# A change to a kernel

A Trainium2 kernel in Tile. Each change is traced through the code before it is run; then its result is given, and at the end why.

## The inputs

From the reference program:

~~~python
D_MODEL = 1024
BATCH = 1
SEQ = 1024
DEPTH = 1
PLE_DIM = 256
MIX_WIDTH = D_MODEL
POOL_WIDTH = MIX_WIDTH // 2
POOL_WINDOWS = (2, 4, 8, 16)
N_POOL_GROUPS = len(POOL_WINDOWS)
POOL_GROUP = POOL_WIDTH // N_POOL_GROUPS
HEAD_DIM = 64
ATTN_WIDTH = MIX_WIDTH - POOL_WIDTH
N_Q_HEADS = ATTN_WIDTH // HEAD_DIM
N_KV_HEADS = 2
GQA_GROUP = N_Q_HEADS // N_KV_HEADS
KV_WIDTH = N_KV_HEADS * HEAD_DIM
IN_WIDTH = POOL_WIDTH + ATTN_WIDTH + 2 * KV_WIDTH
WINDOW = 128
BLOCK = 128
D_FF = 4 * D_MODEL
LN_EPS = 1e-5
DEEPNORM_ALPHA = (2 * DEPTH) ** 0.25
DEEPNORM_BETA = (8 * DEPTH) ** -0.25
NEG_INF = -1e30
kernel_name = "hymba_pool_swa_deepnorm_layer"
_drawn_inputs = setup_inputs
def setup_inputs(seed: int = 0) -> dict:
    key = jax.random.key(seed)
    ks = jax.random.split(key, 16)
    f32 = jnp.float32
    def nrm(k, shape, std):
        return jax.random.normal(k, shape, f32) * std
    return {
        "x": nrm(ks[0], (BATCH, SEQ, D_MODEL), 1.0),
        "p": nrm(ks[1], (DEPTH, BATCH, SEQ, PLE_DIM), 1.0),
        "w_in": nrm(ks[2], (DEPTH, D_MODEL, IN_WIDTH), D_MODEL ** -0.5),
        "w_pool": nrm(ks[3], (DEPTH, N_POOL_GROUPS, POOL_GROUP, POOL_GROUP), POOL_GROUP ** -0.5),
        "pool_scale": 1.0 + nrm(ks[4], (DEPTH, POOL_WIDTH), 0.1),
        "attn_sinks": nrm(ks[5], (DEPTH, N_Q_HEADS), 0.5),
        "w_out": nrm(ks[6], (DEPTH, MIX_WIDTH, D_MODEL), MIX_WIDTH ** -0.5 * DEEPNORM_BETA),
        "ln1_g": 1.0 + nrm(ks[7], (DEPTH, D_MODEL), 0.05),
        "ln1_b": nrm(ks[8], (DEPTH, D_MODEL), 0.02),
        "w_ff1": nrm(ks[9], (DEPTH, D_MODEL, D_FF), D_MODEL ** -0.5),
        "w_ff2": nrm(ks[10], (DEPTH, D_FF, D_MODEL), D_FF ** -0.5 * DEEPNORM_BETA),
        "ln2_g": 1.0 + nrm(ks[11], (DEPTH, D_MODEL), 0.05),
        "ln2_b": nrm(ks[12], (DEPTH, D_MODEL), 0.02),
        "w_ple": nrm(ks[13], (DEPTH, PLE_DIM, D_MODEL), PLE_DIM ** -0.5),
        "w_ple_gate": nrm(ks[14], (DEPTH, D_MODEL, D_MODEL), D_MODEL ** -0.5),
        "b_ple_gate": nrm(ks[15], (DEPTH, D_MODEL), 0.02),
    }
def setup_inputs(seed=0):
    import zlib
    import numpy as np
    out = dict(_drawn_inputs(seed))
    spreads = {}
    factors = {'attn_sinks': 8.0, 'ln1_b': 3.163, 'ln2_b': 3.22, 'b_ple_gate': 8.0}
    for name, (base, spread) in spreads.items():
        noise = np.random.default_rng([zlib.crc32(name.encode()), seed]).standard_normal(out[name].shape)
        drawn = base * np.exp(spread * noise) if base else spread * noise
        out[name] = __import__('jax').numpy.asarray(drawn.astype(out[name].dtype))
    for name, factor in factors.items():
        out[name] = (out[name] * factor).astype(out[name].dtype)
    return out
~~~

## The kernel

This version passes the check below.

~~~python
import concourse.bass as bass
import concourse.tile as tile
from concourse import mybir
from concourse.masks import make_identity
from concourse._compat import with_exitstack
from contextlib import ExitStack
F32 = mybir.dt.float32
F32R = mybir.dt.float32r
AF = mybir.ActivationFunctionType
ALU = mybir.AluOpType
P = 128
D = 1024
S = 1024
HALF = 512
NT = S // P
NK = D // P
DFF = 4096
NPAIR = DFF // P // 2
NQUAD = NPAIR // 2
NH = 8
HD = 64
LN_EPS = 1e-5
ALPHA = 2.0 ** 0.25
WINDOWS = (2, 4, 8, 16)
PAD = 16
SLOPES = [2.0 ** -(h + 1) for h in range(NH)]
FIRST = ((2, 0, 1), (0, 0, 2), (1, 0, 2), (2, 1, 2), (0, 2, 4), (2, 2, 4), (1, 2, 4), (0, 4, 8), (2, 4, 6), (1, 4, 8), (2, 6, 8))
PRODUCTS = {
    1: (((0, 0, 1), (1, 1, 1)), ((0, 0, 1), (1, 1, 1)), ((0, 0, 1), (1, 1, 1))),
    2: (((1, 0, 1), (1, 1, 1)), ((0, 0, 1),), ((1, 0, 1), (1, 1, -1))),
    3: (((0, 0, 1),), ((0, 1, 1), (1, 1, -1)), ((0, 1, 1),)),
    4: (((1, 1, 1),), ((1, 0, 1), (0, 0, -1)), ((1, 0, 1),)),
    5: (((0, 0, 1), (0, 1, 1)), ((1, 1, 1),), ((0, 0, -1), (0, 1, 1))),
    6: (((1, 0, 1), (0, 0, -1)), ((0, 0, 1), (0, 1, 1)), ((1, 1, 1),)),
    7: (((0, 1, 1), (1, 1, -1)), ((1, 0, 1), (1, 1, 1)), ((0, 0, 1),)),
}
SEQUENCE = (1, 5, 4, 3, 7, 6, 2)
MERGE = {7: 4, 6: 3}
QORDER = (6, 7, 0, 1, 2, 3, 4, 5)
NKEEP = 2
STEPS = {
    "a11": ("11", "A", False),
    "s2": ("T2", "B", False),
    "s3": ("T3", "Y", False),
    "s1": ("T1", "Z", False),
    "a12": ("21", "A", True),
    "s4": ("22", "Z", True),
    "a22": ("T4", "Y", True),
}
BLOCK = {"a11": 0, "a12": 1, "a21": 2, "a22": 3}
NPRE = 8
AHEAD = 4
@with_exitstack
def layer(ctx, tc, xT, x, pT, w_in, w_pool, pscale, sinks, w_out, ln1, w1, w2, ln2, w_ple, w_gate, bgate, bias, rcount, out):
    nc = tc.nc
    PSUM = bass.MemoryType.PSUM
    cp = ctx.enter_context(tc.tile_pool(name="cp", bufs=1))
    sb = ctx.enter_context(tc.tile_pool(name="sb", bufs=1))
    uid = [0]
    def nm(s):
        uid[0] += 1
        return f"{s}_{uid[0]}"
    def big(shape, dt=F32R):
        return sb.tile(shape, dt, tag="c", bufs=6, name=nm("c"))
    def wt(shape, dt=F32R):
        return sb.tile(shape, dt, tag="w", bufs=2, name=nm("w"))
    def nat(shape, dt=F32):
        return sb.tile(shape, dt, tag="n", bufs=8, name=nm("n"))
    def stage(shape):
        return sb.tile(shape, F32, tag="st", bufs=2, name=nm("st"))
    def small(shape):
        return sb.tile(shape, F32, tag="sm", bufs=10, name=nm("sm"))
    def high(dst, src, scale=None):
        if scale is None:
            nc.scalar.copy(out=dst, in_=src)
        else:
            nc.scalar.mul(out=dst, in_=src, mul=scale)
    def low(eng, dst, src, hi):
        eng.tensor_tensor(out=dst, in0=src, in1=hi.bitcast(F32), op=ALU.subtract)
    def load_split(dst_h, dst_l, src, shape, eng, st=None):
        st = stage(shape) if st is None else st
        nc.sync.dma_start(out=st, in_=src)
        high(dst_h, st)
        low(eng, dst_l, st, dst_h)
    def mm3(o, ah, al, bh, bl, first, last, more=False):
        nc.tensor.matmul(o, ah, bh, start=first, stop=False, skip_group_check=more)
        nc.tensor.matmul(o, ah, bl, start=False, stop=False, skip_group_check=more)
        nc.tensor.matmul(o, al, bh, start=False, stop=last, skip_group_check=more)
    def add(o, a, b, op=ALU.add):
        nc.vector.tensor_tensor(out=o, in0=a, in1=b, op=op)
    ident = cp.tile([P, P], F32, name="ident")
    make_identity(nc, ident)
    mhalf = cp.tile([P, 1], F32, name="mhalf")
    nc.vector.memset(mhalf, -0.5)
    h_dram = [tc.dram_tile([P, D], F32, name=f"hd{n}") for n in range(NT)]
    f_dram = [tc.dram_tile([P, 2, 2, 2, HALF], F32, name=f"fd{q}") for q in range(NQUAD - NKEEP)]
    pa_ctx = ExitStack()
    pa = pa_ctx.enter_context(tc.tile_pool(name="pa", bufs=1))
    ps_ctx = ExitStack()
    ps = ps_ctx.enter_context(tc.tile_pool(name="ps", bufs=1, space=PSUM))
    def keep(shape, dt=F32R):
        return pa.tile(shape, dt, tag="k", bufs=3, name=nm("k"))
    def tmp(shape, dt=F32):
        return pa.tile(shape, dt, tag="tmp", bufs=1, name=nm("tmp"))
    def row(shape, dt=F32):
        return pa.tile(shape, dt, tag="h", bufs=6, name=nm("h"))
    def acc_ps():
        return ps.tile([P, HALF], F32, tag="mm", bufs=4, name=nm("mm"))
    def tr_ps():
        return ps.tile([P, 4, P], F32, tag="pt", bufs=2, name=nm("pt"))
    xs = [[big([P, 2, 4, HALF]) for _ in range(2)] for _ in range(2)]
    def load_x(t):
        for kp in range(4):
            d = xs[t][kp // 2][:, :, (kp % 2) * 2 : (kp % 2) * 2 + 2, :]
            load_split(d[:, 0], d[:, 1], xT[t, kp], None, nc.vector, nat([P, 2, HALF]))
    def z_mm(o, w, t, k):
        xk = xs[t][k // 4]
        mm3(o, w[:, 0, k, :], w[:, 1, k, :], xk[:, 0, k % 4, :], xk[:, 1, k % 4, :], k == 0, k == NK - 1)
    def z_tile(c, t):
        w = wt([P, 2, NK, P])
        load_split(w[:, 0], w[:, 1], w_in[c], [P, NK, P], nc.vector)
        o = acc_ps()
        for k in range(NK):
            z_mm(o, w, t, k)
        return o
    def z_first():
        w = [wt([P, 2, NK, P]) for _ in range(2)]
        raw = [stage([P, NK, P]) for _ in range(2)]
        xr = [nat([P, 2, HALF]) for _ in range(4)]
        def w_part(c, a, b):
            load_split(w[c][:, 0, a:b], w[c][:, 1, a:b], w_in[c, :, a:b], None, nc.vector, raw[c][:, a:b])
        def x_part(a, b):
            d = xs[0][a // 4][:, :, a % 4 : a % 4 + b - a, :]
            load_split(d[:, 0], d[:, 1], xT[0, a // 2, :, a % 2 : a % 2 + b - a, :], None, nc.vector, xr[a // 2][:, a % 2 : a % 2 + b - a])
        for c, a, b in FIRST:
            if c < 2:
                w_part(c, a, b)
            else:
                x_part(a, b)
        os = [acc_ps() for _ in range(2)]
        for k in range(NK):
            for c in range(2):
                z_mm(os[c], w[c], 0, k)
        return os
    KH = [None] * 2
    def keys(t, o):
        KH[t] = keep([P, 2, 2, HALF])
        for g in range(2):
            r = slice(g * HD, (g + 1) * HD)
            high(KH[t][0:HD, 0, g, :], o[r, :])
            high(KH[t][HD:P, 0, g, :], o[r, :])
            low(nc.vector, KH[t][0:HD, 1, g, :], o[r, :], KH[t][0:HD, 0, g, :])
            low(nc.vector, KH[t][HD:P, 1, g, :], o[r, :], KH[t][HD:P, 0, g, :])
    VV = [None]
    def values(t, o):
        if t == 0:
            VV[0] = keep([P, NT, 2, 2, HD])
        vt = row([P, HALF])
        nc.scalar.copy(out=vt, in_=o)
        pv = tr_ps()
        for b in range(4):
            nc.tensor.transpose(pv[:, b, :], vt[:, b * P : (b + 1) * P], ident)
        v4 = pv.rearrange("p b (g d) -> p b g d", g=2)
        dst = VV[0][:, 4 * t : 4 * t + 4]
        for g in range(2):
            high(dst[:, :, g, 0, :], v4[:, :, g, :])
            low(nc.vector, dst[:, :, g, 1, :], v4[:, :, g, :], dst[:, :, g, 0, :])
    QQ = [[None] * 4 for _ in range(2)]
    def queries(t, half):
        for j in (2 * half, 2 * half + 1):
            o = z_tile(2 + j, t)
            q = nat([P, 2, HALF], F32R)
            QQ[t][j] = q
            for i in range(2):
                r = slice(i * HD, (i + 1) * HD)
                sc = HD ** -0.5 / SLOPES[2 * j + i]
                high(q[0:HD, i, :], o[r, :], sc)
                nc.vector.scalar_tensor_tensor(
                    out=q[HD:P, i, :], in0=o[r, :], scalar=sc, in1=q[0:HD, i, :].bitcast(F32),
                    op0=ALU.mult, op1=ALU.subtract,
                )
    mixA = [None] * 2
    def attention(n):
        t, c = n // 4, (n % 4) * P
        yt = pa.tile([P, 4, P], F32, tag="y", bufs=2, name=nm("y"))
        lo = 0 if n else 1
        k0 = lo * P
        for g in range(2):
            e = pa.tile([P, 4, 2 * P + 1], F32, tag="e", bufs=2, name=nm("e"))
            st = small([P, 16])
            for j in range(2):
                s = ps.tile([P, 2, 2 * P], F32, tag="s", bufs=1, name=nm("s"))
                for i in range(2):
                    ql = QQ[t][2 * g + j][:, i, c : c + P]
                    if n % 4:
                        parts = [(slice(0, 2 * P), KH[t], c - P, 2 * P)]
                    elif n:
                        parts = [(slice(0, P), KH[t - 1], HALF - P, P), (slice(P, 2 * P), KH[t], c, P)]
                    else:
                        parts = [(slice(P, 2 * P), KH[t], c, P)]
                    for dst, kt, kk, kn in parts:
                        nc.tensor.matmul(s[:, i, dst], ql, kt[:, 0, g, kk : kk + kn], start=True, stop=False)
                        nc.tensor.matmul(s[:, i, dst], ql, kt[:, 1, g, kk : kk + kn], start=False, stop=True)
                for i in range(2):
                    h = 4 * g + 2 * j + i
                    nc.vector.tensor_tensor_reduce(
                        out=e[:, 2 * j + i, k0 : 2 * P], in0=s[:, i, k0 : 2 * P], in1=nd[:, k0 : 2 * P],
                        scale=SLOPES[h], scalar=sink_sb[:, h : h + 1], op0=ALU.add, op1=ALU.max,
                        accum_out=st[:, 2 * j + i : 2 * j + i + 1],
                    )
            nc.gpsimd.tensor_copy(out=e[:, :, 2 * P], in_=sink_sb[:, 4 * g : 4 * g + 4])
            nc.vector.tensor_scalar(out=st[:, 4:8], in0=st[:, 0:4], scalar1=-1.0, scalar2=None, op0=ALU.mult)
            for i in range(4):
                nc.scalar.activation(
                    out=e[:, i, k0 : 2 * P + 1], in_=e[:, i, k0 : 2 * P + 1], func=AF.Exp,
                    bias=st[:, 4 + i : 5 + i], scale=1.0, accum_out=st[:, 8 + i : 9 + i],
                )
            nc.vector.reciprocal(out=st[:, 12:16], in_=st[:, 8:12])
            for i in range(4):
                nc.vector.tensor_scalar(
                    out=e[:, i, k0 : 2 * P], in0=e[:, i, k0 : 2 * P], scalar1=st[:, 12 + i : 13 + i], scalar2=None, op0=ALU.mult
                )
            av = ps.tile([P, HALF], F32, tag="av", bufs=1, name=nm("av"))
            for kb in range(lo, 2):
                pt = tr_ps()
                for i in range(4):
                    nc.tensor.transpose(pt[:, i, :], e[:, i, kb * P : (kb + 1) * P], ident)
                pp = pa.tile([P, 2, 4, P], F32R, tag="pp", bufs=2, name=nm("pp"))
                high(pp[:, 0], pt)
                low(nc.vector, pp[:, 1], pt, pp[:, 0])
                blk = n - 1 + kb
                nc.tensor.matmul(av, VV[0][:, blk, g], pp[:, 0], start=(kb == lo), stop=False)
                nc.tensor.matmul(av, VV[0][:, blk, g], pp[:, 1], start=False, stop=(kb == 1))
            yl = pa.tile([P, HALF], F32, tag="yl", bufs=1, name=nm("yl"))
            nc.scalar.copy(out=yl[0:HD], in_=av[HD:P, :])
            nc.vector.tensor_tensor(
                out=yt[g * HD : (g + 1) * HD].rearrange("p a b -> p (a b)"), in0=av[0:HD, :], in1=yl[0:HD], op=ALU.add
            )
        if n % 4 == 0:
            mixA[t] = big([P, 2, 4, HALF])
        m = mixA[t]
        high(m[:, 0, :, c : c + P], yt)
        low(nc.gpsimd, m[:, 1, :, c : c + P], yt, m[:, 0, :, c : c + P])
    mixP = [None] * 2
    wp = pa.tile([P, 2, 4, P], F32R, name="wp")
    halo = pa.tile([P, 4, PAD], F32, name="halo")
    nc.gpsimd.memset(halo, 0.0)
    steps = [(gi, t) for t in range(2) for gi in (3, 2, 1, 0)]
    ahead = []
    def pooling(n):
        for _ in range(n):
            while steps and len(ahead) < 2:
                gi, t = steps.pop(0)
                ahead.append((gi, t, z_tile(6 + gi, t)))
            pool_group(*ahead.pop(0))
    def pool_group(gi, t, o):
        win = WINDOWS[gi]
        u = row([P, PAD + HALF])
        nc.gpsimd.tensor_copy(out=u[:, 0:PAD], in_=halo[:, gi, :])
        nc.scalar.copy(out=u[:, PAD:], in_=o)
        if t == 0:
            nc.gpsimd.tensor_copy(out=halo[:, gi, :], in_=u[:, HALF : HALF + PAD])
        sums = [row([P, PAD + HALF]) for _ in range(2)]
        cur, a, side = 1, u, 0
        while cur < win:
            d0 = 2 * cur - 1
            b = sums[side]
            nc.gpsimd.tensor_tensor(out=b[:, d0:], in0=a[:, d0:], in1=a[:, d0 - cur : PAD + HALF - cur], op=ALU.add)
            a, side, cur = b, 1 - side, 2 * cur
        dd = sums[side][:, PAD:]
        nc.vector.scalar_tensor_tensor(
            out=dd, in0=a[:, PAD:], scalar=1.0 / win, in1=u[:, PAD:], op0=ALU.mult, op1=ALU.subtract
        )
        if t == 0:
            f = win - 1
            nc.gpsimd.tensor_tensor(out=dd[:, 0:f], in0=a[:, PAD : PAD + f], in1=rc[:, 0:f], op=ALU.mult)
            nc.gpsimd.tensor_tensor(out=dd[:, 0:f], in0=dd[:, 0:f], in1=u[:, PAD : PAD + f], op=ALU.subtract)
        dT = tmp([P, 2, HALF], F32R)
        high(dT[:, 0], dd)
        low(nc.gpsimd, dT[:, 1], dd, dT[:, 0])
        y = acc_ps()
        mm3(y, wp[:, 0, gi, :], wp[:, 1, gi, :], dT[:, 0], dT[:, 1], True, True)
        if mixP[t] is None:
            mixP[t] = big([P, 2, 4, HALF])
        m = mixP[t]
        high(m[:, 0, gi, :], y, psc[:, gi : gi + 1])
        nc.vector.scalar_tensor_tensor(
            out=m[:, 1, gi, :], in0=y, scalar=psc[:, gi : gi + 1], in1=m[:, 0, gi, :].bitcast(F32),
            op0=ALU.mult, op1=ALU.subtract,
        )
    first = z_first()
    keys(0, first[0])
    sink_sb = pa.tile([P, NH], F32, name="sink_sb")
    nc.sync.dma_start(out=sink_sb, in_=sinks.partition_broadcast(P))
    psc = pa.tile([P, 4], F32, name="psc")
    nc.sync.dma_start(out=psc, in_=pscale)
    rc = pa.tile([P, PAD], F32, name="rc")
    nc.sync.dma_start(out=rc, in_=rcount.partition_broadcast(P))
    nd = pa.tile([P, 2 * P], F32, name="nd")
    nc.sync.dma_start(out=nd, in_=bias)
    values(0, first[1])
    hn = [None] * NT
    def layer_norm(y, gb, plus):
        st = small([P, 2, 6])
        for i in range(2):
            nc.vector.bn_stats(out=st[:, i, :], in_=y[:, i * HALF : (i + 1) * HALF])
        mv = small([P, 8])
        nc.vector.bn_aggr(out=mv[:, 0:2], in_=st.rearrange("p a b -> p (a b)"))
        v, r0, e, r, m = (mv[:, i : i + 1] for i in range(2, 7))
        nc.vector.tensor_scalar(out=v, in0=mv[:, 1:2], scalar1=LN_EPS, scalar2=None, op0=ALU.add)
        nc.gpsimd.tensor_tensor(out=r0, in0=v, in1=mhalf, op=ALU.pow)
        nc.vector.scalar_tensor_tensor(out=e, in0=r0, scalar=v, in1=r0, op0=ALU.mult, op1=ALU.mult)
        nc.vector.tensor_scalar(out=e, in0=e, scalar1=-0.5, scalar2=1.5, op0=ALU.mult, op1=ALU.add)
        nc.vector.tensor_tensor(out=r, in0=r0, in1=e, op=ALU.mult)
        nc.vector.tensor_scalar(out=m, in0=mv[:, 0:1], scalar1=-1.0, scalar2=None, op0=ALU.mult)
        nc.scalar.activation(out=y, in_=y, func=AF.Identity, bias=m, scale=1.0)
        nc.vector.scalar_tensor_tensor(out=y, in0=y, scalar=r, in1=gb[0], op0=ALU.mult, op1=ALU.mult)
        for i in range(2):
            cs = slice(i * HALF, (i + 1) * HALF)
            plus[i].tensor_tensor(out=y[:, cs], in0=y[:, cs], in1=gb[1][:, cs], op=ALU.add)
    def transposed(y, j, pt):
        for k in range(4):
            kt = 4 * j + k
            nc.tensor.transpose(pt[:, k, :], y[:, kt * P : (kt + 1) * P], ident)
        return pt
    def out_load(dst, dh, kk, st):
        load_split(dst[:, 0], dst[:, 1], w_out[dh, kk], None, nc.gpsimd, st)
    def out_mm(o, n, k, w):
        m = (mixP if k < 4 else mixA)[n // 4]
        c = (n % 4) * P
        mm3(o, m[:, 0, k % 4, c : c + P], m[:, 1, k % 4, c : c + P], w[:, 0, k % 2, :], w[:, 1, k % 2, :], k == 0, k == NK - 1)
    def residual(n, dh, o):
        v = hn[n][:, dh * HALF : (dh + 1) * HALF]
        nc.vector.scalar_tensor_tensor(out=v, in0=v, scalar=ALPHA, in1=o, op0=ALU.mult, op1=ALU.add)
    def out_left(t, staging):
        blocks = range(4 * t, 4 * t + 4)
        for n in blocks:
            hn[n] = nat([P, D])
            nc.sync.dma_start(out=hn[n], in_=x[n * P : (n + 1) * P, :])
        os = [acc_ps() for _ in blocks]
        for k in range(NK):
            if k % 2 == 0:
                w = wt([P, 2, 2, HALF])
                out_load(w, 0, k // 2, staging())
            for n in blocks:
                out_mm(os[n % 4], n, k, w)
        for n in blocks:
            residual(n, 0, os[n % 4])
    wo = []
    def out_right(n):
        o = acc_ps()
        for k in range(NK):
            out_mm(o, n, k, wo[k // 4][:, k // 2 % 2])
        residual(n, 1, o)
    queries(0, 0)
    load_x(1)
    queries(0, 1)
    for n in range(4):
        attention(n)
    queries(1, 0)
    load_split(wp[:, 0], wp[:, 1], w_pool, [P, 4, P], nc.gpsimd)
    pooling(1)
    keys(1, z_tile(0, 1))
    pooling(2)
    queries(1, 1)
    values(1, z_tile(1, 1))
    attention(4)
    pooling(1)
    attention(5)
    pooling(1)
    attention(6)
    pooling(3)
    attention(7)
    pa_ctx.close()
    p1 = ctx.enter_context(tc.tile_pool(name="p1", bufs=1, reuse_waits="tile"))
    def temp(shape=(P, HALF)):
        return p1.tile(list(shape), F32, tag="t", bufs=6, name=nm("t"))
    def part(shape=(P, 2, 4, P), dt=F32R):
        return p1.tile(list(shape), dt, tag="ws", bufs=6, name=nm("ws"))
    def wide(tag, shape, dt):
        return p1.tile(shape, dt, tag=tag, bufs=1, name=nm(tag))
    X = {}
    raw = [None] * 4
    def split_to(name, c, src, eng):
        cs = slice(c * P, (c + 1) * P)
        dh = X[name][:, 0, :, cs]
        high(dh, src)
        low(eng, X[name][:, 1, :, cs], src, dh)
    def tr_av():
        return ps.tile([P, 4, P], F32, tag="av", bufs=1, name=nm("av"))
    def norm1(n):
        t, c = n // 4, n % 4
        layer_norm(hn[n], gb1, (nc.gpsimd, nc.gpsimd))
        a = transposed(hn[n], 0, tr_ps())
        b = transposed(hn[n], 1, tr_av())
        if t == 0:
            raw[c] = nat([P, 2, 4, P])
            nc.scalar.copy(out=raw[c][:, 0], in_=a)
            split_to("11", c, a, nc.vector)
            nc.scalar.copy(out=raw[c][:, 1], in_=b)
            split_to("21", c, b, nc.vector)
        else:
            r12, t1, t2 = (temp((P, 4, P)) for _ in range(3))
            nc.scalar.copy(out=r12, in_=a)
            add(t1, a, raw[c][:, 0], ALU.subtract)
            add(t2, b, t1, ALU.subtract)
            split_to("22", c, b, nc.vector)
            add(r12, b, r12, ALU.subtract)
            split_to("T1", c, t1, nc.gpsimd)
            split_to("T2", c, t2, nc.gpsimd)
            split_to("T3", c, r12, nc.vector)
            nc.gpsimd.tensor_tensor(out=t2, in0=raw[c][:, 1], in1=t2, op=ALU.subtract)
            split_to("T4", c, t2, nc.gpsimd)
        nc.scalar.mul(out=hn[n], in_=hn[n], mul=ALPHA)
        nc.gpsimd.dma_start(out=h_dram[n], in_=hn[n])
    def w_split(src):
        s = part()
        high(s[:, 0], src)
        low(nc.vector, s[:, 1], src, s[:, 0])
        return s
    def prod(o, s, name, more=False):
        xb = X[name]
        for k in range(4):
            mm3(o, s[:, 0, k, :], s[:, 1, k, :], xb[:, 0, k, :], xb[:, 1, k, :], k == 0 and not more, k == 3, more)
    def relu2(dst, src):
        nc.scalar.activation(out=dst, in_=src, func=AF.Relu)
        nc.scalar.activation(out=dst, in_=dst, func=AF.Square)
    def early(p):
        r = wt([P, 2, 4, P], F32)
        nc.sync.dma_start(out=r, in_=w1[p, :, 0:2])
        s = [w_split(r[:, i]) for i in range(2)]
        o = acc_ps()
        prod(o, s[0], "11")
        nc.scalar.copy(out=pre[:, p], in_=o)
        def rest():
            prod(o, s[1], "21", True)
            v = temp()
            relu2(v, o)
            nc.gpsimd.dma_start(out=f_dram[p // 2][:, 0, 0, p % 2], in_=v)
        return rest
    out_left(0, lambda: stage([P, 2, HALF]))
    for j in range(2):
        w = big([P, 2, 2, 2, HALF])
        for i in range(2):
            out_load(w[:, i], 1, 2 * j + i, stage([P, 2, HALF]))
        wo.append(w)
    gb1 = [stage([P, D]) for _ in range(2)]
    for j in range(2):
        nc.sync.dma_start(out=gb1[j], in_=ln1[j].partition_broadcast(P))
    for n in range(4):
        out_right(n)
    X["11"], X["21"] = (big([P, 2, 4, HALF]) for _ in range(2))
    for n in range(4):
        norm1(n)
    out_left(1, lambda: part((P, 2, HALF), F32))
    for n in range(4, NT):
        out_right(n)
    pre = wide("pre", [P, NPRE, HALF], F32)
    X["22"] = wide("x7", [P, 2, 4, HALF], F32R)
    for name in ("T1", "T2", "T3", "T4"):
        X[name] = big([P, 2, 4, HALF])
    rest = early(0)
    for p in range(1, NPRE + 1):
        if p % 2 and p // 2 < 4:
            norm1(4 + p // 2)
        after = early(p) if p < NPRE else None
        rest()
        rest = after
    ps_ctx.close()
    pf = ctx.enter_context(tc.tile_pool(name="pf", bufs=1, space=PSUM, reuse_waits="tile"))
    def bank(shape=(P, HALF)):
        return pf.tile(list(shape), F32, tag="f", bufs=8, name=nm("f"))
    raws, sums = {}, {}
    def source(p, name):
        if p not in raws:
            raws[p] = wt([P, 4, 4, P], F32)
            nc.sync.dma_start(out=raws[p], in_=w1[p])
        r = raws[p]
        if name in BLOCK:
            return r[:, BLOCK[name]]
        if name == "s2":
            sums[p] = stage([P, 2, 4, P])
            add(sums[p][:, 0], r[:, 2], r[:, 3])
            add(sums[p][:, 1], sums[p][:, 0], r[:, 0], ALU.subtract)
        elif name == "s3":
            add(r[:, 2], r[:, 0], r[:, 2], ALU.subtract)
            return r[:, 2]
        elif name == "s4":
            add(sums[p][:, 1], r[:, 1], sums[p][:, 1], ALU.subtract)
        return sums[p][:, 0 if name == "s1" else 1]
    FF = {}
    def hidden_block(p, m, n, make):
        key = (p // 2, m, n)
        if key not in FF:
            FF[key] = nat([P, 2, HALF])
        dst = FF[key][:, p % 2, :]
        make(dst)
        if p % 2 and p // 2 < NQUAD - NKEEP:
            nc.gpsimd.dma_start(out=f_dram[p // 2][:, m, n], in_=FF[key])
    B, U = {}, {}
    def square_sum(u, o):
        def make(dst):
            add(dst, u, o)
            relu2(dst, dst)
        return make
    def square_sum_v(u, o):
        def make(dst):
            add(dst, u, o)
            nc.vector.scalar_tensor_tensor(out=dst, in0=dst, scalar=0.0, in1=dst, op0=ALU.max, op1=ALU.mult)
        return make
    def finish(p, name):
        if name == "a11":
            U[p, 1] = temp()
            nc.scalar.copy(out=U[p, 1], in_=B[p, "A"])
        elif name == "s2":
            U[p, 2] = temp()
            add(U[p, 2], pre[:, p] if p < NPRE else U[p, 1], B[p, "B"])
        elif name == "s3":
            U[p, 3] = temp()
            add(U[p, 3], U[p, 2], B[p, "Y"])
        elif name == "s1":
            hidden_block(p, 1, 1, square_sum(U[p, 3], B[p, "Z"]))
        elif name == "a12":
            hidden_block(p, 0, 0, lambda dst: relu2(dst, B[p, "A"]))
        elif name == "a22":
            hidden_block(p, 1, 0, square_sum(U[p, 2], B[p, "Y"]))
        else:
            hidden_block(p, 0, 1, square_sum_v(U[p, 2], B[p, "Z"]))
    order = []
    for p in range(NPAIR - 2):
        order += [(p, name) for name in STEPS if p >= NPRE or name not in ("a11", "a12")]
    for name in STEPS:
        order += [(p, name) for p in (NPAIR - 2, NPAIR - 1)]
    ready = {}
    for i in range(len(order) + AHEAD):
        if i < len(order):
            ready[i] = w_split(source(*order[i]))
        if i < AHEAD:
            continue
        p, name = order[i - AHEAD]
        xb, where, more = STEPS[name]
        if not more:
            B[p, where] = bank()
        prod(B[p, where], ready.pop(i - AHEAD), xb, more)
        finish(p, name)
    def incoming(shape=(P, 2, HALF)):
        return part(shape, F32)
    hidden = {}
    def hid(q, t, k):
        return hidden[q][:, k, t] if q in hidden else FF[q, k, t]
    SIGN = {1: ALU.add, -1: ALU.subtract}
    units = [(i, q) for i in SEQUENCE for q in QORDER]
    blocks, operands = {}, {}
    right = wide("x7", [P, 2, 2, 2, HALF], F32R)
    def fetch(u):
        i, q = units[u]
        tb = PRODUCTS[i][1]
        first = incoming()
        nc.sync.dma_start(out=first, in_=w2[q, tb[0][0], tb[0][1]])
        blocks[u] = [first]
        if len(tb) == 2:
            src = w2[q, tb[1][0], tb[1][1]]
            if tb[1][2] == 1:
                nc.gpsimd.dma_start(out=first, in_=src, accum_op=ALU.add)
            else:
                second = incoming()
                nc.sync.dma_start(out=second, in_=src)
                blocks[u].append(second)
    def split2(s, src):
        high(s[:, 0], src)
        low(nc.vector, s[:, 1], src, s[:, 0])
        return s
    def prepare(u):
        i, q = units[u]
        ta = PRODUCTS[i][0]
        a = hid(q, *ta[0][:2])
        if len(ta) == 2:
            sa = stage([P, 2, HALF])
            eng = nc.gpsimd if i in (6, 2) else nc.vector
            eng.tensor_tensor(out=sa, in0=a, in1=hid(q, *ta[1][:2]), op=SIGN[ta[1][2]])
            a = sa
        b = blocks[u]
        if len(b) == 2:
            add(b[0], b[0], b[1], ALU.subtract)
        operands[u] = split2(wt([P, 2, 2, HALF]), a), split2(right[:, u % 2], b[0])
    def multiply(u, banks):
        i, q = units[u]
        a, b = operands.pop(u)
        first, last, more = q == QORDER[0], q == QORDER[-1], i in MERGE
        for r in range(2):
            for c in range(4):
                cs = slice(c * P, (c + 1) * P)
                mm3(banks[c], a[:, 0, r, cs], a[:, 1, r, cs], b[:, 0, r, :], b[:, 1, r, :], first and r == 0 and not more, last and r == 1, more)
    acc = []
    def gather(i, c, bk):
        copies = {}
        for t, dh, sign in PRODUCTS[i][2]:
            n, cs = 4 * t + c, slice(dh * HALF, (dh + 1) * HALF)
            if i in (7, 6, 2):
                add(acc[n][:, cs], acc[n][:, cs], bk, SIGN[sign])
                continue
            if sign not in copies:
                copies[sign] = temp()
                high(copies[sign], bk, None if sign == 1 else -1.0)
            nc.gpsimd.dma_start(out=h_dram[n][:, cs], in_=copies[sign], accum_op=ALU.add)
    gates = {}
    def gate_load(j):
        if j == 0:
            gates["b"] = nat([P, D])
            nc.sync.dma_start(out=gates["b"], in_=bgate.partition_broadcast(P))
        w = gates[j] = big([P, 2, 2, D])
        src = w_gate[2 * j * P :] if j < 4 else (w_ple, pT)[j - 4]
        for k in range(2):
            load_split(w[:, 0, k], w[:, 1, k], src[k * P : (k + 1) * P, :], None, nc.vector, incoming((P, D)))
    def gate_in(n):
        h2 = wt([P, 2, NK, P])
        for j in range(2):
            pt = transposed(acc[n], j, bank((P, 4, P)))
            dh = h2[:, 0, 4 * j : 4 * j + 4, :]
            high(dh, pt)
            low(nc.vector, h2[:, 1, 4 * j : 4 * j + 4, :], pt, dh)
        return h2
    def norm2(n):
        layer_norm(acc[n], gb2, (nc.gpsimd, nc.vector))
    for u in range(3):
        fetch(u)
    prepare(0)
    banks_of, pending = {}, []
    for u, (i, q) in enumerate(units):
        k = QORDER.index(q)
        if u < NQUAD - NKEEP:
            hidden[u] = big([P, 2, 2, 2, HALF], F32)
            nc.sync.dma_start(out=hidden[u], in_=f_dram[u])
        if u + 3 < len(units):
            fetch(u + 3)
        if u + 1 < len(units):
            prepare(u + 1)
        if k == 0:
            banks_of[i] = banks_of[MERGE[i]] if i in MERGE else [bank() for _ in range(4)]
        if i == 2 and k == 7:
            h2s = [gate_in(0)]
        multiply(u, banks_of[i])
        if i != 2 or k >= 5:
            for _ in range(2):
                if pending:
                    pending.pop(0)()
        if k == 7:
            pending += [lambda c=c, i=i: gather(i, c, banks_of[i][c]) for c in range(4)]
        if i == 7 and k == 3:
            quarter = wide("pre", [P, 4, D], F32)
            for n in range(4):
                acc.append(quarter[:, n])
                nc.sync.dma_start(out=acc[n], in_=h_dram[n])
        if i == 6:
            if k == 0:
                gb2 = [incoming((P, D)) for _ in range(2)]
                for j in range(2):
                    nc.sync.dma_start(out=gb2[j], in_=ln2[j].partition_broadcast(P))
            if k in (2, 4, 6):
                norm2(k // 2 - 1)
        if i == 2:
            if k == 0:
                norm2(3)
            if k == 2:
                for n in range(4, NT):
                    acc.append(nat([P, D]))
                    nc.sync.dma_start(out=acc[n], in_=h_dram[n])
            if k >= 2:
                gate_load(k - 2)
    for piece in pending:
        piece()
    b3, wl, pTs = gates["b"], gates[4], gates[5]
    for n in range(4, NT):
        norm2(n)
    for n in range(NT):
        if n + 1 < NT:
            h2s.append(gate_in(n + 1))
        h2 = h2s[n]
        cols = [slice(0, HALF), slice(HALF, D)] if n < NT - 1 else [slice(0, HALF), slice(HALF, HALF + HALF // 2), slice(HALF + HALF // 2, D)]
        def ple(cs):
            o = bank()[:, 0 : cs.stop - cs.start]
            for k in range(2):
                pk = pTs[:, :, k, n * P : (n + 1) * P]
                mm3(o, pk[:, 0], pk[:, 1], wl[:, 0, k, cs], wl[:, 1, k, cs], k == 0, k == 1)
            return o
        def gate(cs):
            o = bank()[:, 0 : cs.stop - cs.start]
            for k in range(NK):
                w = gates[k // 2]
                mm3(o, h2[:, 0, k, :], h2[:, 1, k, :], w[:, 0, k % 2, cs], w[:, 1, k % 2, cs], k == 0, k == NK - 1)
            return o
        def result(cs, gt, pl):
            sg = temp()[:, 0 : cs.stop - cs.start]
            nc.vector.tensor_tensor(out=sg, in0=b3[:, cs], in1=gt, op=ALU.add)
            nc.scalar.activation(out=sg, in_=sg, func=AF.Sigmoid)
            nc.vector.tensor_tensor(out=sg, in0=sg, in1=pl, op=ALU.mult)
            nc.vector.tensor_tensor(out=sg, in0=sg, in1=acc[n][:, cs], op=ALU.add)
            nc.sync.dma_start(out=out[n * P : (n + 1) * P, cs], in_=sg)
        if n == 0:
            gts = [gate(cs) for cs in cols]
            for cs, gt in zip(cols, gts):
                result(cs, gt, ple(cs))
        else:
            for cs in cols:
                pl = ple(cs)
                result(cs, gate(cs), pl)
_NAMES = ["xT", "x", "pT", "w_in", "w_pool", "pscale", "sinks", "w_out", "ln1", "w1", "w2", "ln2", "w_ple", "w_gate", "bgate", "bias", "rcount"]
def _layout(x, p, w_in, w_pool, pool_scale, attn_sinks, w_out, ln1_g, ln1_b, w_ff1, w_ff2, ln2_g, ln2_b, w_ple, w_ple_gate, b_ple_gate):
    import numpy as np
    x, p, w_in, w_pool, w_out, w_ff1, w_ff2, w_ple, w_ple_gate = (np.asarray(a) for a in (x, p, w_in, w_pool, w_out, w_ff1, w_ff2, w_ple, w_ple_gate))
    xT = x[0].T.reshape(4, 2, P, 2, HALF).transpose(3, 0, 2, 1, 4)
    win = w_in[0].reshape(NK, P, 10, P).transpose(2, 1, 0, 3)[[8, 9, 4, 5, 6, 7, 0, 1, 2, 3]]
    wpool = w_pool[0].transpose(1, 0, 2)
    psc = np.asarray(pool_scale)[0].reshape(4, P).T
    rows = np.concatenate([np.arange(512)] + [512 + h * HD + np.arange(HD) for i in range(4) for h in (i, 4 + i)])
    wo = w_out[0][rows].reshape(4, 2, P, 2, HALF).transpose(3, 0, 2, 1, 4)
    w1 = w_ff1[0].reshape(2, 4, P, NPAIR, 2, P).transpose(3, 2, 4, 0, 1, 5).reshape(NPAIR, P, 4, 4, P)
    w2 = w_ff2[0].reshape(NQUAD, 2, 2, P, 2, HALF).transpose(0, 2, 4, 3, 1, 5)
    dist = np.arange(P)[:, None] + P - np.arange(2 * P)[None, :]
    band = (dist >= 0) & (dist < P)
    bias = np.where(band, -dist, -1e33).astype(np.float32)
    rcount = (1.0 / np.arange(1, PAD + 1)).astype(np.float32)
    return {
        "xT": xT, "x": x[0], "pT": p[0, 0].T, "w_in": win, "w_pool": wpool, "pscale": psc, "sinks": np.asarray(attn_sinks)[0],
        "w_out": wo, "ln1": np.stack([np.asarray(ln1_g)[0], np.asarray(ln1_b)[0]]), "w1": w1, "w2": w2,
        "ln2": np.stack([np.asarray(ln2_g)[0], np.asarray(ln2_b)[0]]), "w_ple": w_ple[0], "w_gate": w_ple_gate[0],
        "bgate": np.asarray(b_ple_gate)[0], "bias": bias, "rcount": rcount,
    }
def kernel(**inputs):
    import numpy as np
    import concourse.bacc as bacc
    from concourse.bass_utils import run_bass_kernel_spmd
    nc = bacc.Bacc("TRN2", target_bir_lowering=False, num_devices=1, dynamic_dma_scratch_size=1024)
    arrays, args = {}, []
    laid = _layout(**inputs)
    for name in _NAMES:
        a = np.ascontiguousarray(laid[name])
        arrays[f"in_{name}"] = a
        args.append(nc.dram_tensor(f"in_{name}", a.shape, mybir.dt.from_np(a.dtype), kind="ExternalInput").ap())
    out = nc.dram_tensor("out_0", (S, D), F32, kind="ExternalOutput").ap()
    with tile.TileContext(nc, schedule_with_timeline_sim=True) as tc:
        layer(tc, *args, out)
    r = run_bass_kernel_spmd(nc, [arrays], core_ids=[0])
    return r.results[0]["out_0"].reshape(1, S, D)
~~~

## The check

Each version is built for the chip and then run in the instruction-level simulator with its race detector on. The run must end, and the outputs must be finite and agree with the reference within bounds. A version can fail by a data race, a semaphore race, a deadlock, NaN or inf, wrong values, a read of memory that it has not written, or a refusal by the build. The simulator fills memory that was never written with NaN and refuses most reads of bytes that still belong to an earlier tile. Tile gives a tile its slot at its first write; tiles of one tag take their slots in the order in which the code first writes them, while other ready work may be reordered; a deadlock over slots is found when the kernel is built.

## Change 1, to the kernel above

~~~diff
--- before.py
+++ after.py
@@ -70,6 +70,10 @@
         return sb.tile(shape, F32, tag="st", bufs=2, name=nm("st"))
     def small(shape):
         return sb.tile(shape, F32, tag="sm", bufs=10, name=nm("sm"))
+    nat([P, D])
+    stage([P, D])
+    wt([P, 2, NK, P])
+    small([P, 16])
     def high(dst, src, scale=None):
         if scale is None:
             nc.scalar.copy(out=dst, in_=src)
@@ -450,9 +454,9 @@
     for n in range(4):
         out_right(n)
     X["11"], X["21"] = (big([P, 2, 4, HALF]) for _ in range(2))
+    out_left(1, lambda: part((P, 2, HALF), F32))
     for n in range(4):
         norm1(n)
-    out_left(1, lambda: part((P, 2, HALF), F32))
     for n in range(4, NT):
         out_right(n)
     pre = wide("pre", [P, NPRE, HALF], F32)
@@ -531,27 +535,10 @@
         order += [(p, name) for name in STEPS if p >= NPRE or name not in ("a11", "a12")]
     for name in STEPS:
         order += [(p, name) for p in (NPAIR - 2, NPAIR - 1)]
-    ready = {}
-    for i in range(len(order) + AHEAD):
-        if i < len(order):
-            ready[i] = w_split(source(*order[i]))
-        if i < AHEAD:
-            continue
-        p, name = order[i - AHEAD]
-        xb, where, more = STEPS[name]
-        if not more:
-            B[p, where] = bank()
-        prod(B[p, where], ready.pop(i - AHEAD), xb, more)
-        finish(p, name)
     def incoming(shape=(P, 2, HALF)):
         return part(shape, F32)
-    hidden = {}
-    def hid(q, t, k):
-        return hidden[q][:, k, t] if q in hidden else FF[q, k, t]
-    SIGN = {1: ALU.add, -1: ALU.subtract}
     units = [(i, q) for i in SEQUENCE for q in QORDER]
     blocks, operands = {}, {}
-    right = wide("x7", [P, 2, 2, 2, HALF], F32R)
     def fetch(u):
         i, q = units[u]
         tb = PRODUCTS[i][1]
@@ -566,6 +553,26 @@
                 second = incoming()
                 nc.sync.dma_start(out=second, in_=src)
                 blocks[u].append(second)
+    ready = {}
+    for i in range(len(order) + AHEAD):
+        if i == len(order) - 3:
+            fetch(0)
+            fetch(1)
+        if i < len(order):
+            ready[i] = w_split(source(*order[i]))
+        if i < AHEAD:
+            continue
+        p, name = order[i - AHEAD]
+        xb, where, more = STEPS[name]
+        if not more:
+            B[p, where] = bank()
+        prod(B[p, where], ready.pop(i - AHEAD), xb, more)
+        finish(p, name)
+    hidden = {}
+    def hid(q, t, k):
+        return hidden[q][:, k, t] if q in hidden else FF[q, k, t]
+    SIGN = {1: ALU.add, -1: ALU.subtract}
+    left, right = (wide(tag, [P, 2, 2, 2, HALF], F32R) for tag in ("pre", "x7"))
     def split2(s, src):
         high(s[:, 0], src)
         low(nc.vector, s[:, 1], src, s[:, 0])
@@ -582,7 +589,7 @@
         b = blocks[u]
         if len(b) == 2:
             add(b[0], b[0], b[1], ALU.subtract)
-        operands[u] = split2(wt([P, 2, 2, HALF]), a), split2(right[:, u % 2], b[0])
+        operands[u] = split2(left[:, u % 2], a), split2(right[:, u % 2], b[0])
     def multiply(u, banks):
         i, q = units[u]
         a, b = operands.pop(u)
@@ -596,7 +603,7 @@
         copies = {}
         for t, dh, sign in PRODUCTS[i][2]:
             n, cs = 4 * t + c, slice(dh * HALF, (dh + 1) * HALF)
-            if i in (7, 6, 2):
+            if t == 0 or i in (6, 2):
                 add(acc[n][:, cs], acc[n][:, cs], bk, SIGN[sign])
                 continue
             if sign not in copies:
@@ -622,8 +629,7 @@
         return h2
     def norm2(n):
         layer_norm(acc[n], gb2, (nc.gpsimd, nc.vector))
-    for u in range(3):
-        fetch(u)
+    fetch(2)
     prepare(0)
     banks_of, pending = {}, []
     for u, (i, q) in enumerate(units):
@@ -631,6 +637,12 @@
         if u < NQUAD - NKEEP:
             hidden[u] = big([P, 2, 2, 2, HALF], F32)
             nc.sync.dma_start(out=hidden[u], in_=f_dram[u])
+        if u == 3:
+            for j in range(2):
+                pair = wt([P, 2, D], F32)
+                for n in (2 * j, 2 * j + 1):
+                    acc.append(pair[:, n % 2])
+                    nc.sync.dma_start(out=acc[n], in_=h_dram[n])
         if u + 3 < len(units):
             fetch(u + 3)
         if u + 1 < len(units):
@@ -646,11 +658,6 @@
                     pending.pop(0)()
         if k == 7:
             pending += [lambda c=c, i=i: gather(i, c, banks_of[i][c]) for c in range(4)]
-        if i == 7 and k == 3:
-            quarter = wide("pre", [P, 4, D], F32)
-            for n in range(4):
-                acc.append(quarter[:, n])
-                nc.sync.dma_start(out=acc[n], in_=h_dram[n])
         if i == 6:
             if k == 0:
                 gb2 = [incoming((P, D)) for _ in range(2)]
~~~

### Trace

1. Hunks in order.
   - Top of `layer`: `nat([P, D])`, `stage([P, D])`, `wt([P, 2, NK, P])` and `small([P, 16])` are called with results dropped. Tags `n`, `st`, `w`, `sm`.
   - `out_left(1, ...)` moves ahead of the `norm1(0..3)` loop. Tags `n`, `w`, `ws`, `mm`.
   - `incoming`, `units`, `fetch` move above the feed-forward loop, and `fetch(0)`, `fetch(1)` run at `i == len(order) - 3`. Tag `ws`, 6 slots.
   - `left` is a new `wide("pre", ...)` tile. `operands[u]` uses `left[:, u % 2]` in place of `wt(...)`.
   - `gather` tests `t == 0 or i in (6, 2)` in place of `i in (7, 6, 2)`.
   - `fetch(2)` replaces the three-way loop.
   - At `u == 3`, two `wt([P, 2, D], F32)` tiles become `acc[0..3]`, loaded from `h_dram[0..3]`.
   - The `quarter` load at `i == 7, k == 3` is removed.

2. The dropped tiles. None is ever written, and a tile takes its slot at its first write, so none holds a slot. Sizes per partition: `nat` 1024·4 = 4096 B, equal to `[P, 2, HALF]`; `wt` 2·8·128·4 = 8192 B, the size already in use; `stage` 4096 B, as `[P, NK, P]`; `small` 64 B, as in `attention`. No tag grows.

3. The moved `out_left(1)`. Tag `n` has 8 slots. `hn[0..3]` hold four, and `hn[4..7]` now take the other four before `raw[0] = nat([P, 2, 4, P])` is written. Does `raw[0]` wait on something that waits on it? It needs one of those eight freed. `hn[0]` is last used by `nc.scalar.mul(out=hn[n], ...)` and the store to `h_dram[0]`. Those need the layer norm and the transposes into `a` and `b`, but not `raw[0]`. They follow the copy into `raw` in code, but are ready work that may go ahead, so `hn[0]` can leave and `raw[0]` take its place. The same holds for `raw[1..3]`, each against `hn[1..3]`; the PSUM tiles `pt` (2) and `av` (1) only wait for these copies. This closes on the independence of the scale and store from `raw`, with reordering as the condition.

4. Tag `c` in that stretch. `mixP[0]`, `mixA[0]`, `mixP[1]`, `mixA[1]`, `wo[0]`, `wo[1]` make six. `X["11"]` and `X["21"]` are first written in `norm1(0)`, after `out_right(3)` has made the last read of `mixP[0]` and `mixA[0]`. `out_left(1)` reads `mixP[1]` and `mixA[1]`, which stay. `out_left(1)` takes no `c` tile, so the order of first writes in this tag does not change.

5. The early fetches. `PRODUCTS[1][1]` is `((0, 0, 1), (1, 1, 1))`, so each of `fetch(0)`, `fetch(1)` takes one `incoming()` tile (2·512·4 = 4096 B, equal to a `w_split` tile) and adds the second block by DMA into it; the two DMAs touch the same tile, so the dependency tracking orders them. At `i = len - 3`, `ready` holds `len-7 .. len-4`, four slots; the fetches take the fifth and sixth. `ready[len-3]` then waits for `ready[len-7]`, freed by its `prod`, which needs nothing later. That moves on.

6. `left` on `pre`. `[P, 2, 2, 2, HALF]` is 8·512·4 = 16384 B, equal to `[P, NPRE, HALF]` = 8·512·4. The old tile's last read is `pre[:, p]` for p = 7 in `finish`, well before `prepare(0)` writes `left[:, 0]`. Halves alternate on `u % 2`: `prepare(u + 1)` writes the half that `multiply(u - 1)` read, an ordinary write-after-read dependency. The removed `quarter` tile was the other later user of tag `pre`, so nothing competes.

7. `gather` and the new `acc`. `acc[0..3]` load at u = 3 (i = 1, k = 3). The first gathers are queued at u = 7 and run from u = 8, so `acc[n]` exists for n = c in 0..3. Which products have t = 0: 1, 5, 3, 7. Before u = 3 no accumulating DMA touches `h_dram[0..3]`, and afterwards none does, since t = 0 goes to `add(acc[n]...)`. For t = 1 from 6 and 2, `acc[4..7]` are appended at i = 2, k = 2, and the gathers of 6 wait for k >= 5. The lists line up: indices 0..3 first, then 4..7. `norm2(0)` runs at i = 6, k = 2; gathers of 7 run at k = 0 and 1, two per trip, so all four are traced before it.

8. Slots of tag `w`. `wt` has `bufs=2`. At u = 3 the two `pair` tiles are written by DMA; they replace the last `raws` tiles, which `source` has finished with. From then on both slots belong to the pairs: pair 0 holds `acc[0]`, `acc[1]`; pair 1 holds `acc[2]`, `acc[3]`. `operands` no longer draws on this tag, so the loop through i = 6 needs no third tile.

9. Who draws on tag `w` next? `gate_in`, unchanged: `h2 = wt([P, 2, NK, P])`. It is called as `h2s = [gate_in(0)]` at i = 2, k = 7. Its first write, `high(dh, pt)`, needs a `w` slot. Which can be free? Pair 0 is last read by `result(...)` for n = 0 and n = 1, through `in1=acc[n][:, cs]`; pair 1 by `result` for n = 2 and n = 3.

10. Follow `result` for n = 0. Its `gt` comes from `gate(cs)`, whose matmuls read `h2 = h2s[0]`. So `h2s[0]` needs a slot; the slot needs `result(0)` and `result(1)` (or 2 and 3) finished; `result(0)` needs `gate`, which needs `h2s[0]`. For the other slot, `result(2)` needs `h2s[2]`, which is first written after `h2s[0]` in the same tag. Both ways round the loop closes.

11. Could a partial release break it? A slot is released per tile after all its accessors; `pair` is one tile seen through two slices, so even finishing `acc[0]` would not free it. In the old code `acc[0..3]` sat in `quarter` on tag `pre`, and the last `operands` tile in `w` was freed by `multiply`; that freedom is gone. Reordering ready work cannot help, since no accessor on the cycle is ready.

12. Weighing. Steps 2 to 7 close. The cycle in step 10 depends on no timing: two `w` slots, both pinned by `acc[0..3]` until the results, and the results need a third `w` tile. A deadlock over slots is found when the kernel is built, so it is met before any value is computed. The forecast is a deadlock at `gate_in(0)`.

Verdict before the run: it deadlocks (chance of passing: 3 in 100).

### Result

The version deadlocked.

~~~text
DeadlockException: Deadlock detected!
Tile w_877_6858 (needed by I-6864, InstTensorCopy from kernel.py::79) is waiting for a slot of tag 'w' of pool 'sb' (bufs=2); all of that tag's slots are held by w_717_4971, w_718_4974.
If the tiles on a line above must be live at the same time, raise bufs= for their tag or give some of them another tag.
  line 748, in kernel: with tile.TileContext(nc, schedule_with_timeline_sim=True) as tc:
~~~

## Trying a fix

Steps 9 and 10 found this fault: w_877_6858 is the `h2` tile of `gate_in(0)`. The holders w_717_4971 and w_718_4974 are the two `pair` tiles, which fill `bufs=2` until `result`. The repair puts `h2` in the halves of `left`, which `multiply` has finished reading.

~~~diff
--- before.py
+++ after.py
@@ -621,10 +621,10 @@
             load_split(w[:, 0, k], w[:, 1, k], src[k * P : (k + 1) * P, :], None, nc.vector, incoming((P, D)))
     def gate_in(n):
-        h2 = wt([P, 2, NK, P])
+        h2 = left[:, n % 2].rearrange("p a b (c d) -> p a b c d", c=4)
         for j in range(2):
             pt = transposed(acc[n], j, bank((P, 4, P)))
-            dh = h2[:, 0, 4 * j : 4 * j + 4, :]
+            dh = h2[:, 0, j]
             high(dh, pt)
-            low(nc.vector, h2[:, 1, 4 * j : 4 * j + 4, :], pt, dh)
+            low(nc.vector, h2[:, 1, j], pt, dh)
         return h2
     def norm2(n):
@@ -695,5 +695,5 @@
             for k in range(NK):
                 w = gates[k // 2]
-                mm3(o, h2[:, 0, k, :], h2[:, 1, k, :], w[:, 0, k % 2, cs], w[:, 1, k % 2, cs], k == 0, k == NK - 1)
+                mm3(o, h2[:, 0, k // 4, k % 4, :], h2[:, 1, k // 4, k % 4, :], w[:, 0, k % 2, cs], w[:, 1, k % 2, cs], k == 0, k == NK - 1)
             return o
         def result(cs, gt, pl):
~~~

`gate_in` no longer asks for a `w` slot, and each half of `left` has the needed 8192 B. `gate_in(0)` writes half 0 while `multiply(55)` reads half 1; `gate_in(n + 1)` reuses the half that `gate(n - 1)` read, an ordinary tracked dependency. No space is added. The remaining risks are the five-dimensional view and a later fault in the moved accumulators, which the deadlock hid; neither shows in the code. Chance of passing: 87 in 100.

The patched version passed the check.

The pass confirms that `gate_in` can live in the halves of `left`, and that no second fault stops this version; it does not test each hunk alone, and the patched version was not run on a chip. The patch cures the fault and keeps the whole change. `h2` keeps two buffers, so no overlap between successive `gate_in` calls is given up. A new tile of tag `pre` was another place, at the price of holding `gate_in(0)` until `multiply(55)` ends.

## Why change 1 failed

A tile whose slot can be freed only by instructions that themselves need a later tile of the same tag deadlocks once such tiles fill the tag. The rule follows from the slots of `bufs=2` and from the chain `result`, `gate`, `h2`. In the kernel before the change `acc[0..3]` sat in `quarter` under tag `pre`, and the `operands` tiles in `w` were freed by `multiply`, so `h2` found slots.

On a chip. The build stops while the instructions are being ordered, so no program exists and nothing reaches a chip.

The trace in hindsight. The forecast of the trace was right, and steps 8 to 11 decided it. Step 3 rested on ready work passing the copy into `raw[0]`, and step 5 on six slots of tag `ws` for four tiles in `ready` and two fetched blocks. Both stretches are unchanged in the patched version, whose pass shows that they build. The pass also agrees with steps 6 and 7: `left` on tag `pre` and the direct adds into `acc[0..3]` gave values within the bounds.

To carry over. When a change moves long-lived tiles into a tag with few slots, list every later first write in that tag and check whether the readers that would free those slots themselves need one of those later tiles.
